# A change to a kernel

A Trainium2 kernel in raw Bass. Each change is traced through the code before it is run; then its result is given, and at the end why.

## The inputs

From the reference program:

~~~python
D_MODEL = 2048
BATCH = 1
SEQ = 256
DEPTH = 1
DEC_BATCH = 8
DEC_SEQ = 8
PAST_LEN = 2048
PAGE_SIZE = 128
HEAD_DIM = 64
ATTN_WIDTH = D_MODEL // 2
N_HEADS_A = ATTN_WIDTH // HEAD_DIM
N_KV_HEADS = 4
GQA = N_HEADS_A // N_KV_HEADS
KV_WIDTH = N_KV_HEADS * HEAD_DIM
CMP_BLOCK = 32
CMP_STRIDE = 16
SEL_BLOCK = 64
SEL_TOPK = 16
WINDOW = 512
SEL_Q_BLOCK = 32
WIN_Q_BLOCK = 128
NUM_BUCKETS = 32
MAX_DISTANCE = 128
SSM_WIDTH = D_MODEL // 4
SSM_GROUP = 16
SSM_GROUPS = SSM_WIDTH // SSM_GROUP
SSM_STATE = 64
GMLP_WIDTH = D_MODEL // 4
GMLP_GROUPS = 4
GMLP_GROUP_DIM = GMLP_WIDTH // GMLP_GROUPS
CHUNK = 128
MIX_WIDTH = ATTN_WIDTH + SSM_WIDTH + GMLP_WIDTH
IN_SPLITS = (ATTN_WIDTH, 6 * KV_WIDTH, 3 * N_HEADS_A, SSM_WIDTH, GMLP_WIDTH, GMLP_WIDTH)
IN_WIDTH = ATTN_WIDTH + 6 * KV_WIDTH + 3 * N_HEADS_A + SSM_WIDTH + 2 * GMLP_WIDTH
MOE_GROUPS = 4
EXPERTS_PER_GROUP = 4
N_EXPERTS = MOE_GROUPS * EXPERTS_PER_GROUP
INNER_TOP_K = 2
D_EXPERT = D_MODEL // 4
EPS = 1e-6
~~~

The reference program's inputs, by name, type and shape:

~~~text
x_prompt: float32 [1, 256, 2048]
x_sample: float32 [8, 8, 2048]
cache_kv_cmp: float32 [160, 1, 128, 4, 2, 64]
cache_kv_sel: float32 [160, 1, 128, 4, 2, 64]
cache_kv_win: float32 [8, 1, 512, 4, 2, 64]
state_ssm_re: float32 [8, 1, 32, 64]
state_ssm_im: float32 [8, 1, 32, 64]
page_table: int32 [8, 16]
rel_bias: float32 [32, 16]
norm_mix: float32 [1, 2048]
w_in: float32 [1, 2048, 4144]
qk_norm: float32 [1, 4, 64]
cmp_pos: float32 [1, 2, 32, 64]
cmp_w1: float32 [1, 2, 2048, 64]
cmp_w2: float32 [1, 2, 64, 64]
ssm_a_re: float32 [1, 32, 64]
ssm_a_im: float32 [1, 32, 64]
ssm_log_dt: float32 [1, 32]
ssm_b_re: float32 [1, 32, 64, 16]
ssm_b_im: float32 [1, 32, 64, 16]
ssm_c_re: float32 [1, 32, 16, 64]
ssm_c_im: float32 [1, 32, 16, 64]
ssm_d: float32 [1, 512]
ssm_glu_w: float32 [1, 512, 512]
ssm_glu_b: float32 [1, 512]
gmlp_norm: float32 [1, 512]
gmlp_ws: float32 [1, 4, 128, 128]
gmlp_bs: float32 [1, 4, 128]
out_norm: float32 [1, 2048]
w_out: float32 [1, 2048, 2048]
norm_ffn: float32 [1, 2048]
router_group_w: float32 [1, 2048, 4]
router_group_b: float32 [1, 4]
router_expert_w: float32 [1, 4, 2048, 4]
router_expert_b: float32 [1, 4, 4]
expert_w1: float32 [1, 16, 2048, 512]
expert_w3: float32 [1, 16, 2048, 512]
expert_w2: float32 [1, 16, 512, 2048]
~~~

## The kernel

This version passes the check below. Parts that the changes do not touch are left out, as marked.

~~~python
from contextlib import ExitStack
import numpy as np
import concourse.bass as bass
from concourse import mybir
F32 = mybir.dt.float32
F32R = mybir.dt.float32r
I32 = mybir.dt.int32
ALU = mybir.AluOpType
ACT = mybir.ActivationFunctionType
AX_X = mybir.AxisListType.X
P = 128
D = 2048
KT = D // P
SEQ, NB, NS = 256, 8, 8
NTS = NB * NS
T = SEQ + NTS
# ... lines 17 to 21 left out
HD, NQ, NKV, G = 64, 16, 4, 4
AW, KVW = 1024, 256
WIN = 512
SELB, TOPK = 64, 16
NBLK = (PAST + NS + SELB - 1) // SELB
NC_S = (PAST - 32) // 16 + 1
NC_P = (SEQ - 32) // 16 + 1
IN_W = 4144
O_Q, O_KV, O_GATE, O_U, O_UG, O_VG = 0, 1024, 2560, 2608, 3120, 3632
SCALE = HD ** -0.5
EPS = 1e-6
NEG = -1e30
D0 = WIN + NS - 1
LB = D0 + SEQ
TRI = 3 * P - 1
# ... lines 37 to 43 left out
def constants():
# ... lines 45 to 79 left out
    at, off = {}, 0
    for k, a in c.items():
        pack[:a.shape[0], off:off + a.shape[1]] = a
        at[k] = (off, a.shape[0], a.shape[1])
# ... lines 84 to 93 left out
def view(ap, *dims):
    return bass.AP(ap.tensor, ap.offset, [list(ap.ap[0])] + [list(d) for d in dims])
def dram(ap, offset, *dims):
    return bass.AP(ap.tensor, offset, [list(d) for d in dims])
class Chain:
    def __init__(self, eng, sem, base=0):
        self.eng, self.sem, self.base, self.n = eng, sem, base, 0
# ... lines 101 to 104 left out
    def wait(self, n=None):
# ... lines 106 to 118 left out
def split_turned_act(act, jobs, tmp, sems, high_T):
    turned, stored, high, low = sems
# ... lines 121 to 125 left out
def split_turned_dve(dve, jobs, bank, tmp, gain, sems, high_T, low_T):
    turned, stored, high, low = sems
# ... lines 128 to 132 left out
    for n, (t, k0) in enumerate(jobs):
        r = ROWS[t]
        dve.wait_ge(turned, n + 1)
        if n >= 2:
            dve.wait_ge(low, n - 1)
        dve.tensor_tensor(tmp[n % 2][:, :, :r], view(bank(n), (P, 4), (1, r)), view(gain(k0), (1, 4), (0, r)), ALU.mult).then_inc(stored, 1)
# ... lines 139 to 141 left out
def phase_norm_in(nc, m, io):
    with ExitStack() as ctx:
# ... lines 144 to 149 left out
        rstd = ctx.enter_context(nc.sbuf_tensor("norm_rstd", [P, 3], F32))
        tps = ctx.enter_context(nc.psum_tensor("norm_tps", [P, 4, 512], F32))
        const_in, feat_in, gain_in = m.sem("const_in"), m.sem("feat_in"), m.sem("gain_in")
        x_in = [m.sem(f"x_in{t}") for t in range(3)]
        eps_set, feat_turned, feat_ready = m.sem("eps_set"), m.sem("feat_turned"), m.sem("feat_ready")
# ... lines 155 to 160 stand in the diff
        C = m.const
        @block.sync
        def _(sp):
            for t in range(3):
# ... lines 165 to 170 stand in the diff
                src = io[name]
                sp.dma_start(frow[o:o + rows, :], dram(src, 0, (P, rows), (1, P))).then_inc(feat_in, 16)
# ... lines 173 to 185 stand in the diff
                dve.reciprocal(rstd[:r, t:t + 1], rms[:r, t:t + 1]).then_inc(rstd_ready, 1)
                dve.wait_ge(rstd_ready, t + 1)
                dve.tensor_scalar(h[:r, t, :], x[:r, t, :], rstd[:r, t:t + 1], None, ALU.mult).then_inc(h_ready, 1)
            dve.wait_ge(feat_ready, 1)
# ... lines 190 to 192 left out
        def _(act):
            act.wait_ge(eps_set, 2)
            for t in range(3):
# ... lines 196 to 201 left out
                act.activation(rms[:r, t:t + 1], ssq[:r, t:t + 1], ACT.Sqrt, bias=m.eps[:r, :], scale=1.0 / D).then_inc(rms_ready, 1)
            split_turned_act(act, jobs, tmp, sems, m.hTh)
        @block.tensor
        def _(pe):
# ... lines 206 to 211 stand in the diff
                pe.wait_ge(h_ready, t + 1)
                if n >= 2:
                    pe.wait_ge(stored, n - 1)
# ... lines 215 to 218 left out
                mm.then_inc(turned, 1)
# ... lines 220 to 273 left out
def stream_act(act, z, copy_out):
# ... lines 275 to 278 left out
    act.sem_inc(z.used, 4)
# ... lines 280 to 285 left out
def phase_project(nc, m, io):
    with ExitStack() as ctx:
        acc = [[ctx.enter_context(nc.psum_tensor(f"proj_acc{c}{t}", [P, 512], F32)) for t in range(3)] for c in range(2)]
        highs = [ctx.enter_context(nc.sbuf_tensor(f"w_in_high{q}", [P, 4, PCH], F32)) for q in range(4)]
        lows = [ctx.enter_context(nc.sbuf_tensor(f"w_in_low{q}", [P, 4, PCH], F32)) for q in range(4)]
        free_v, free_a = m.sem("proj_acc_free_v"), m.sem("proj_acc_free_a")
        second = [ctx.enter_context(nc.sbuf_tensor(f"proj_second{c}", [NTS, PCH], F32)) for c in range(2)]
        z = Stream(m, "proj", NPCH // 2, PCH, io["w_in"], lambda k: m.hTh[:, k, :], lambda k: m.hTl[:, k, :], m.wslot, highs, lows, m.w_in_landed)
# ... lines 294 to 299 stand in the diff
        @block.gpsimd
# ... lines 301 to 306 left out
        def _(dve):
# ... lines 308 to 314 left out
            dve.sem_inc(free_v, 2)
            stream_dve(dve, z, copy_out)
        @block.scalar
        def _(act):
# ... lines 319 to 321 left out
            act.sem_inc(free_a, 2)
# ... lines 323 to 331 left out
def compress_weights(sp, m, io):
    for kv in range(2):
        for half in range(2):
            col = (half ^ kv) * HD
            sp.dma_start(m.w1[:, kv, :, col:col + HD],
                         dram(io["cmp_w1"], (kv * 2048 + half * 1024) * HD, (HD, P), (P * HD, 8), (1, HD))).then_inc(m.cmp_w_in, 16)
# ... lines 338 to 344 stand in the diff
class Sequence:
# ... lines 346 to 362 left out
def phase_compress(nc, m, io):
    kv_flat = NKV * 2 * HD
    with ExitStack() as ctx:
        sb = lambda n, sh: ctx.enter_context(nc.sbuf_tensor(n, sh, F32))
        psm = lambda n, sh: ctx.enter_context(nc.psum_tensor(n, sh, F32))
        xT, late, pre, gel = sb("cmp_xT", [P, 4 * 8 * P]), sb("cmp_late_half", [P, 512]), sb("cmp_pre", [P, 512]), sb("cmp_gelu", [P, 512])
        ksq, kinv = sb("cmp_ksq", [P, 2 * NC_S]), sb("cmp_kinv", [P, 2 * NC_S])
# ... lines 370 to 376 stand in the diff
        turned, stored_v, stored_a = n_("turned"), n_("stored_v"), n_("stored_a")
# ... lines 378 to 384 stand in the diff
        late_rows = (slice(HD, P), slice(0, HD))
        rows = (slice(0, HD), slice(HD, P))
        @block.sync
        def _(sp):
            for t in range(2):
                sp.dma_start(dram(io["p_kv_cmp"], t * P * kv_flat, (kv_flat, P), (1, kv_flat)),
# ... lines 391 to 404 stand in the diff
                sp.dma_start(view(m.cmp_pages[0][:, 0, r2 * HD:], (P, 8), (1, HD)),
                             dram(io["p_kv_cmp"], r2 * 512, (1024, P), (HD, 8), (1, HD))).then_inc(m.p_pages_in, 16)
        @block.gpsimd
        def _(pool):
            for b in range(1, NB):
                if b > 1:
                    pool.wait_ge(turned, seqs[b - 2].end)
                load_compress_pages(pool, m, io, b, 1)
        @block.tensor
        def _(pe):
# ... lines 415 to 418 left out
            def turn(q, kv):
                for g in range(q.tiles):
# ... lines 421 to 425 left out
                    mm.then_inc(turned, 1)
            def turn_heads(q, t):
                r = ROWS[t]
                pe.wait_ge(pairs_ready, t + 1)
                for g in range(4):
# ... lines 431 to 433 left out
                    mm.then_inc(turned, 1)
# ... lines 435 to 456 left out
                mm.then_inc(made, 1)
# ... lines 458 to 467 stand in the diff
                    half = (n // 8) ^ kv
# ... lines 469 to 475 stand in the diff
                    pe.wait_ge(m.p_pages_in, 32)
# ... lines 477 to 491 left out
        def store_turned(eng, copy, q, kv, me, sem):
            for g in range(q.tiles):
                n = q.first[kv] + g
                if n % 2 == me:
                    eng.wait_ge(turned, n + 1)
                    copy(xT[:, g * 512:(g + 1) * 512], tps[:, n % 4, :]).then_inc(sem, 1)
        def store_heads(eng, copy, q, t, me, sem):
            for g in range(4):
                n = q.heads + g
                if n % 2 == me:
                    eng.wait_ge(turned, n + 1)
                    copy(m.qkT[:, 3 * g:3 * g + 3, t * P:t * P + ROWS[t]], view(tps[:, n % 4, :], (P, 3), (1, ROWS[t]))).then_inc(sem, 1)
        @block.vector
        def _(dve):
# ... lines 506 to 526 left out
                dve.scalar_tensor_tensor(out=q.kc, in0=q.kc, scalar=gain, in1=kinv[:, :n], op0=ALU.mult, op1=ALU.mult).then_inc(k_step, 1)
            def head_squares(t):
# ... lines 529 to 536 stand in the diff
                dve.wait_ge(head_sum, t + 1)
            def head_pairs(t):
                r = ROWS[t]
                q = view(m.proj[:r, t, O_Q:], (HD, NQ), (1, HD))
# ... lines 541 to 546 left out
                if t:
                    dve.wait_ge(turned, seqs[HEADS_IN[t - 1]].heads + 4)
                for p in range(2):
                    v.mark(dve.tensor_tensor(view(hw[:r, 8 * p, :], (HD, 2), (2 * HD, G), (1, HD)),
                                             view(m.proj[:r, t, O_Q + p * 512:], (G * HD, 2), (HD, G), (1, HD)),
                                             view(m.qkg[:r, 0, :], (0, 2), (0, G), (1, HD)), ALU.mult))
# ... lines 553 to 560 stand in the diff
                store_turned(dve, dve.tensor_copy, q, 0, 0, stored_v)
                if s == 1:
# ... lines 563 to 630 left out
def phase_prompt_attention(nc, m, io):
    steps = [(t, h) for t in range(2) for h in range(NKV)]
    kv_flat = NKV * 2 * HD
    with ExitStack() as ctx:
        sb = lambda n, sh: ctx.enter_context(nc.sbuf_tensor(n, sh, F32))
        lg = [sb(f"pa_logits{u}", [P, 2, G, 2 * P]) for u in range(2)]
        lc = [sb(f"pa_logits_cmp{u}", [P, G, 16]) for u in range(2)]
        mx, nmx = sb("pa_max", [P, 12]), [sb(f"pa_neg_max{u}", [P, 12]) for u in range(2)]
        den = [sb(f"pa_den{u}", [P, 12]) for u in range(2)]
        rden, ok, fac = sb("pa_rden", [P, 12]), sb("pa_any_key", [P, 4]), sb("pa_fac", [P, 12])
        pT, pTc = sb("pa_pT", [P, 4, 512]), sb("pa_pTc", [NC_P, 512])
        osw, oc = sb("pa_osw", [P, 2, G * HD]), sb("pa_oc", [P, G * HD])
        S = ctx.enter_context(nc.psum_tensor("pa_S", [P, 4, 512], F32))
        X = ctx.enter_context(nc.psum_tensor("pa_X", [P, 512], F32))
        tps = ctx.enter_context(nc.psum_tensor("pa_tps", [P, 2, 512], F32))
        O = ctx.enter_context(nc.psum_tensor("pa_O", [P, 512], F32))
        bias_tri = sb("pa_bias", [P, NQ, 2 * P])
        near = sb("bias_new_keys", [P, NS])
        qz = sb("pa_q_padded", [P, NQ, 2 * P])
        n_ = lambda n: m.sem("pa_" + n)
        q_zeroed, q_padded = n_("q_zeroed"), n_("q_padded")
        tri_in, bias_in, gate_out, gate_in = n_("tri_in"), n_("bias_in"), n_("gate_out"), n_("gate_in")
        logits, logits_read, neg_max, probs = n_("logits"), n_("logits_read"), n_("neg_max"), n_("probs")
        turned, stored, pv, o_read, v_step = n_("turned"), n_("stored"), n_("pv"), n_("o_read"), n_("v_step")
        block = ctx.enter_context(nc.Block())
        def groups(t):
            return [(0, 0)] + [(br, kt) for br in (1, 2) for kt in range(t + 1)]
        first = [0]
        for t, h in steps:
            first.append(first[-1] + len(groups(t)))
        @block.sync
        def _(sp):
            sp.wait_ge(m.rep_out, 16)
            sp.dma_start(bias_tri[:], dram(io["bias_rep"], P - 1, (NQ * TRI - 1, P), (TRI, NQ), (1, 2 * P))).then_inc(tri_in, 16)
            sp.dma_start(io["gate_rows"], m.proj[:NTS, 2, O_GATE:O_GATE + 48]).then_inc(gate_out, 16)
            for i in range(NS):
                to = slice(i, P, NS)
                sp.dma_start(m.bias_win[to, :], dram(io["bias_rows"], NS - 1 - i, (LB, NQ), (1, WIN))).then_inc(bias_in, 16)
                sp.dma_start(near[to, :], dram(io["bias_rows"], D0 - i, (LB, NQ), (1, NS))).then_inc(bias_in, 16)
                sp.dma_start(m.bias_cmp[to, NC_S - 7:], dram(io["bias_rows"], D0 - 97 - i, (LB, NQ), (16, 7))).then_inc(bias_in, 16)
            sp.wait_ge(gate_out, 16)
            for i in range(NS):
                for br in range(3):
                    sp.dma_start(m.gate_s[i:P:NS, br, :],
                                 dram(io["gate_rows"], i * 48 + br * NQ, (1, NQ), (48 * NS, NB))).then_inc(gate_in, 16)
# ... lines 676 to 692 left out
        def _(pe):
            def score(i):
                t, h = steps[i]
# ... lines 696 to 703 stand in the diff
                    for br in range(2):
                        pe.matmul(S[:, br * 2 + g // 2, g % 2 * 256:g % 2 * 256 + (t + 1) * P], q,
                                  m.qkT[:, 8 + br * 2 + p, :(t + 1) * P], start=True, stop=True)
                    mm = pe.matmul(X[:, g * 16:g * 16 + nc_], q, m.kc_p[:, p * NC_P:p * NC_P + nc_], start=True, stop=True)
                mm.then_inc(logits, 1)
            pe.wait_ge(q_padded, 1)
            score(0)
            for i, (t, h) in enumerate(steps):
                nc_ = NC_P if t else 7
                if i + 1 < len(steps):
                    score(i + 1)
                pe.wait_ge(probs, i + 1)
                for j, (br, kt) in enumerate(groups(t)):
                    n = first[i] + j
                    if n >= 2:
                        pe.wait_ge(stored, n - 1)
                    for g in range(G):
                        if br:
                            mm = pe.transpose(tps[:, n % 2, g * P:(g + 1) * P], lg[i % 2][:, br - 1, g, kt * P:(kt + 1) * P], m.const("ident"))
                        else:
# ... lines 724 to 731 stand in the diff
                    pe.matmul(X[:, 256 + g * HD:256 + (g + 1) * HD], pTc[:nc_, g * P:(g + 1) * P],
                              m.vc_p[:nc_, h * HD:(h + 1) * HD], start=True, stop=True)
                    for br in (1, 2):
                        for kt in range(t + 1):
                            v = O_KV + br * kv_flat + h * 2 * HD + HD
                            mm = pe.matmul(O[:, (br - 1) * 256 + g * HD:(br - 1) * 256 + (g + 1) * HD],
                                           pT[:, (br - 1) * 2 + kt, g * P:(g + 1) * P], m.proj[:, kt, v:v + HD],
# ... lines 739 to 741 left out
        def _(dve):
            v = Chain(dve, v_step)
            dve.wait_ge(q_zeroed, 1)
            for hh in range(2):
                rows = slice(hh * HD, hh * HD + HD)
                for p in range(2):
                    c = dve.tensor_copy(qz[rows, (2 * p + hh) * G:(2 * p + hh + 1) * G, :], m.qkT[rows, p * G:(p + 1) * G, :2 * P])
            c.then_inc(q_padded, 1)
            dve.wait_ge(tri_in, 16)
            def logits_and_maxima(i):
                t, h = steps[i]
                nk, nc_ = (t + 1) * P, NC_P if t else 7
                L, Lc = lg[i % 2], lc[i % 2]
                tri = bias_tri[:, h * G, (1 - t) * P:]
                dve.wait_ge(logits, i + 1)
                for br in range(2):
                    v.mark(dve.scalar_tensor_tensor(out=view(L[:, br, 0, :], (2 * P, G), (1, nk)), in0=view(S[:, br * 2, :], (256, G), (1, nk)),
                                                    scalar=SCALE, in1=view(tri, (2 * P, G), (1, nk)), op0=ALU.mult, op1=ALU.add))
                dve.scalar_tensor_tensor(out=Lc[:, :, :nc_], in0=view(X[:], (16, G), (1, nc_)), scalar=SCALE,
                                         in1=view(bias_tri[:, h * G, (1 - t) * P + 31:], (2 * P, G), (16, nc_)),
                                         op0=ALU.mult, op1=ALU.add).then_inc(logits_read, 1)
                v.wait()
                dve.wait_ge(logits_read, i + 1)
                v.mark(dve.tensor_reduce(mx[:, 4:12], view(L[:, 0, 0, :], (2 * P, 2 * G), (1, nk)), AX_X, ALU.max))
                v.link(dve.tensor_reduce(mx[:, 0:4], Lc[:, :, :nc_], AX_X, ALU.max))
                dve.tensor_scalar(nmx[i % 2][:], mx[:], -1.0, None, ALU.mult).then_inc(neg_max, 1)
                dve.wait_ge(neg_max, i + 1)
            logits_and_maxima(0)
            for i, (t, h) in enumerate(steps):
                if i + 1 < len(steps):
# ... lines 772 to 783 left out
                dve.tensor_tensor(o, oc[:], osw[:, 1, :], ALU.add).then_inc(o_read, 1)
                dve.wait_ge(o_read, i + 1)
# ... lines 786 to 790 left out
        def _(pool):
            pool.memset(qz[:], 0.0).then_inc(q_zeroed, 1)
        @block.scalar
        def _(act):
            def exps(i):
                t, h = steps[i]
                nk, nc_ = (t + 1) * P, NC_P if t else 7
                L, Lc = lg[i % 2], lc[i % 2]
                act.wait_ge(neg_max, i + 1)
                for g in range(G):
                    act.activation(Lc[:, g, :nc_], Lc[:, g, :nc_], ACT.Exp, bias=nmx[i % 2][:, g:g + 1], accum_out=den[i % 2][:, g:g + 1])
                    for br in range(2):
                        c = 4 + br * G + g
                        e = act.activation(L[:, br, g, :nk], L[:, br, g, :nk], ACT.Exp, bias=nmx[i % 2][:, c:c + 1], accum_out=den[i % 2][:, c:c + 1])
                e.then_inc(probs, 1)
            exps(0)
            for i, (t, h) in enumerate(steps):
                nc_ = NC_P if t else 7
                for j, (br, kt) in enumerate(groups(t)):
                    n = first[i] + j
                    act.wait_ge(turned, n + 1)
                    if i:
                        act.wait_ge(pv, i)
                    if br:
                        act.copy(pT[:, (br - 1) * 2 + kt, :], tps[:, n % 2, :]).then_inc(stored, 1)
                    else:
                        act.copy(pTc[:nc_, :], tps[:nc_, n % 2, :]).then_inc(stored, 1)
# ... lines 818 to 823 left out
class Turned:
    def __init__(self, order, turned0, v0, a0):
        self.at, self.order = {}, order
# ... lines 827 to 833 left out
    def turned(self, name):
# ... lines 835 to 853 left out
def phase_sample_attention(nc, m, io):
    kv_flat = NKV * 2 * HD
    NK = PAST + NTS
    with ExitStack() as ctx:
        sb = lambda n, sh: ctx.enter_context(nc.sbuf_tensor(n, sh, F32))
# ... lines 859 to 862 left out
        Ls, Lw, Lc = sb("sel_logits", [P, NK]), sb("win_logits", [P, WIN + NTS]), sb("cmp_logits", [P, NC_S])
# ... lines 864 to 868 left out
        psm = lambda n, sh: ctx.enter_context(nc.psum_tensor(n, sh, F32))
        tps, S, X, O = psm("sa_tps", [P, 2, 512]), psm("sa_S", [P, 4, 512]), psm("sa_X", [P, 512]), psm("sa_O", [P, 512])
        n_ = lambda n: m.sem("sa_" + n)
        k_in, v_in, wk_in, wv_in = ((n_(x + "_in"), pool_in) for x, pool_in in zip(("sel_k", "sel_v", "win_k", "win_v"), m.pool_in))
        pages_used, wrows_used = n_("pages_used"), n_("wrows_used")
        q_ready, x_ready, turned, stored_v, stored_a = n_("q_ready"), n_("x_ready"), n_("turned"), n_("stored_v"), n_("stored_a")
# ... lines 875 to 881 left out
        stored = {"v": stored_v, "a": stored_a}
        STEP = len(SA_NOW + SA_NEXT + SA_LAST + SA_CMP)
        KEYS_AT = len(SA_NOW + SA_NEXT)
        def load(eng, half, b, kv, wrows, wsem, rows, sem, free=None):
# ... lines 886 to 896 left out
        def load_keys(eng, half, b, free=None):
# ... lines 898 to 1014 left out
        def copy_turned(eng, copy, g, name):
# ... lines 1016 to 1030 left out
            else:
                lo, w = int(name[1]) * 4, 3 if name == "p3" else 4
# ... lines 1033 to 1189 left out
    sb = lambda n, sh: scope.enter_context(nc.sbuf_tensor(n, sh, F32, side="right"))
# ... lines 1191 to 1205 left out
def phase_s5(nc, m, io):
    with ExitStack() as ctx:
        sb = lambda n, sh: ctx.enter_context(nc.sbuf_tensor(n, sh, F32))
        ldt, braw, craw, h0r, glu, in_done = m.s5_ldt, m.s5_b, m.s5_c, m.s5_h0, m.s5_glu, m.s5_in
# ... lines 1210 to 1223 left out
        tps = ctx.enter_context(nc.psum_tensor("s5_tps", [P, 4, 512], F32))
        yps = ctx.enter_context(nc.psum_tensor("s5_yps", [P, 4, 512], F32))
        n_ = lambda n: m.sem("s5_" + n)
        v_step, a_dt, v_arg, a_sin = n_("v_step"), n_("dt"), n_("arg"), n_("sin")
        bx_ready, turned, stored, x_made, x_stored = n_("bx_ready"), n_("turned"), n_("stored"), n_("x_made"), (n_("x_stored_v"), n_("x_stored_a"))
# ... lines 1229 to 1360 left out
        def _(dve):
# ... lines 1362 to 1429 left out
            while w < CH:
                lo = [pw[:, ri, :, :w] for ri in range(2)]
# ... lines 1432 to 1519 left out
def phase_gmlp(nc, m, io):
    with ExitStack() as ctx:
        sb = lambda n, sh: ctx.enter_context(nc.sbuf_tensor(n, sh, F32))
        ws, gain, in_done = m.gm_w, m.gm_gain, m.gm_in
# ... lines 1524 to 1526 left out
        tps = ctx.enter_context(nc.psum_tensor("gm_tps", [P, 512], F32))
        sps = ctx.enter_context(nc.psum_tensor("gm_sps", [NTS, 64], F32))
        mps = ctx.enter_context(nc.psum_tensor("gm_mix", [P, 3, 512], F32))
        n_ = lambda n: m.sem("gm_" + n)
        gelu, summed, rooted, vn, v_step = n_("gelu"), n_("summed"), n_("rooted"), n_("vn"), n_("v_step")
        turned, wT_ready, spread, wS_ready, mixed = n_("turned"), n_("wT_ready"), n_("spread"), n_("wS_ready"), n_("mixed")
# ... lines 1533 to 1603 left out
def phase_merge(nc, m, io):
    with ExitStack() as ctx:
        sb = lambda n, sh: ctx.enter_context(nc.sbuf_tensor(n, sh, F32))
        junk, ssq, rms, rstd = sb("mg_junk", [P, 1024]), sb("mg_ssq", [P, 6]), sb("mg_rms", [P, 6]), sb("mg_rstd", [P, 6])
        tps = ctx.enter_context(nc.psum_tensor("mg_tps", [P, 2, 512], F32))
        n_ = lambda n: m.sem("mg_" + n)
        summed, rooted, normed, turned, stored, v_step = n_("summed"), n_("rooted"), n_("normed"), n_("turned"), n_("stored"), n_("v_step")
# ... lines 1611 to 1679 left out
def phase_out(nc, m, io):
    NCH = D // 512
    with ExitStack() as ctx:
        sb = lambda n, sh: ctx.enter_context(nc.sbuf_tensor(n, sh, F32))
# ... lines 1684 to 1686 left out
        n_ = lambda n: m.sem("out_" + n)
        free_v, free_a, x_in, step = n_("acc_free_v"), n_("acc_free_a"), n_("x_in"), n_("v_step")
        summed, rooted, main = n_("summed"), n_("rooted"), n_("main_added")
        second = sb("out_second", [NTS, 512])
# ... lines 1691 to 1696 stand in the diff
        def _(sp):
            for t in range(3):
# ... lines 1699 to 1704 stand in the diff
                expert_piece(sp, m, io, 0, n)
# ... lines 1706 to 1709 left out
        def _(dve):
# ... lines 1711 to 1721 left out
            dve.sem_inc(free_v, 2)
# ... lines 1723 to 1732 left out
        def _(act):
# ... lines 1734 to 1737 left out
            act.sem_inc(free_a, 2)
            stream_act(act, z, copy_out)
            act.wait_ge(free_v, 2 + NCH)
            for t in range(3):
# ... lines 1742 to 1744 left out
                act.activation(rms[:r, t:t + 1], ssq[:r, t:t + 1], ACT.Sqrt, bias=m.eps[:r, :], scale=1.0 / D).then_inc(rooted, 1)
# ... lines 1746 to 1752 stand in the diff
        mg, eg, gs, gp = sb("rt_mg", [P, 3]), sb("rt_eg", [P, 3, 4]), sb("rt_gs", [P, 3]), sb("rt_gp", [P, 3])
# ... lines 1754 to 1758 left out
        tps = ctx.enter_context(nc.psum_tensor("rt_tps", [P, 2, 512], F32))
# ... lines 1760 to 1766 stand in the diff
        @block.sync
# ... lines 1768 to 1782 stand in the diff
                for k in range(KT):
                    mm = pe.matmul(lps[:r, t, :20], h2T[:, k, t * P:t * P + r], rw[:, k, :], start=(k == 0), stop=(k == KT - 1))
                mm.then_inc(logits, 1)
            pe.wait_ge(oh_ready, 1)
# ... lines 1787 to 1791 left out
            mm.then_inc(counted, 1)
# ... lines 1793 to 1801 left out
        def _(dve):
# ... lines 1803 to 1806 left out
            for n, (t, k0) in enumerate(jobs):
                dve.wait_ge(turned, n + 1)
# ... lines 1809 to 1891 left out
def phase_moe(nc, m, io):
    with ExitStack() as ctx:
        sb = lambda n, sh: ctx.enter_context(nc.sbuf_tensor(n, sh, F32))
# ... lines 1895 to 1901 left out
        X = m.proj[:, 0, D:2 * D]
# ... lines 1903 to 1905 left out
        n_ = lambda n: m.sem("ex_" + n)
        landed, w_high, w_low = m.ex_landed, m.ex_high, m.ex_low
        free, D_ready, D_turned, DT_ready, g_made, g_ready = n_("slot_free"), n_("D_ready"), n_("D_turned"), n_("DT_ready"), n_("g_made"), n_("g_ready")
# ... lines 1909 to 2080 left out
        def _(dve):
# ... lines 2082 to 2105 left out
            with dve.Fori(0, count(dve)) as w:
                dve.wait_ge(g_made, w + 1)
                dve.tensor_copy(gsl[:], B[:, 1, :NE]).then_inc(g_ready, 1)
                for n in range(CHUNKS):
# ... lines 2110 to 2121 left out
                    if mat == "w3" and n % 4 == 3:
                        dve.wait_ge(silu, w * NE + (e + 1))
                        dve.wait_ge(free, used("w3", e, w))
# ... lines 2125 to 2140 left out
def memory(nc, ctx):
    m = Memory()
    m.pack, at = constants()
    m.sem = nc.alloc_semaphore
    sb = lambda name, shape: ctx.enter_context(nc.sbuf_tensor(name, shape, F32))
    m.cpack = sb("cpack", list(m.pack.shape))
    def const(name):
# ... lines 2148 to 2153 stand in the diff
    m.qkg = sb("qk_gain", [P, 4, HD])
    m.qkcol = sb("qk_gain_col", [P, 4])
    m.ptab = ctx.enter_context(nc.sbuf_tensor("page_ids", [1, NB * NPG], I32))
    m.plan = ctx.enter_context(nc.sbuf_tensor("work_plan", [1, 8], I32))
    m.slot, m.gate4 = sb("token_slots", [P, 3, SLOTS]), sb("token_gates", [P, 3, NE])
    m.out_done, m.p_cmp_out, m.rep_out = m.sem("out_done"), m.sem("p_cmp_out"), m.sem("bias_rep_out")
# ... lines 2160 to 2174 left out
    m.sem = phase_sem
# ... lines 2176 to 2186 left out
    sb = lambda n: scope.enter_context(nc.sbuf_tensor(n, [P, 4, 512], F32, side="right"))
# ... lines 2188 to 2190 left out
        ctx.enter_context(nc.allow_non_contiguous_dma(reason="small tables, and diagonals of the bias row"))
        m = memory(nc, ctx)
        def sb(scope, name, shape):
            return scope.enter_context(nc.sbuf_tensor(name, shape, F32))
# ... lines 2195 to 2203 left out
            m.cmp_w_in, m.p_pages_in = m.sem("cmp_w_in"), m.sem("p_pages_in")
# ... lines 2205 to 2211 left out
            m.qkT = sb(s, "qkT", [P, 12, T])
            with ExitStack() as s2:
                m.kc_p, m.vc_p = sb(s2, "kc_p", [P, 2 * NC_P]), sb(s2, "vc_p", [NC_P, KVW])
# ... lines 2215 to 2239 left out
def kernel(**inputs):
# ... lines 2241 to 2245 left out
    io = {}
# ... lines 2247 to 2249 left out
        io[name] = nc.dram_tensor(name, shape, F32, kind="ExternalOutput").ap()
    io["bias_rows"] = nc.dram_tensor("bias_rows", (NQ, LB), F32).ap()
    io["bias_rep"] = nc.dram_tensor("bias_rep", (P, NQ, TRI), F32).ap()
# ... lines 2253 to 2258 left out
~~~

## The check

Each version is built for the chip and then run in the instruction-level simulator with its race detector on. The run must end, and the outputs must be finite and agree with the reference within bounds. A version can fail by a data race, a semaphore race, a deadlock, NaN or inf, wrong values, a read of memory that it has not written, or a refusal by the build. The simulator fills memory that was never written with NaN and refuses most reads of bytes that still belong to an earlier tile. The race detector takes semaphore waits and drains, with what follows from them, as order. Queue order serves between TensorE's matmuls and transposes, except in the row-tile case below; on another engine it does not order a compute instruction's write after an earlier compute instruction's read, whatever the distance. It also counts as data races, when nothing orders them, two engines on one PSUM bank and 32-partition quadrant, reads included; two matmuls from different row tiles of one tiling mode into one bank and quadrant; and two Pool instructions in which different Q7 cores both read or both write the same 16 partitions, the cores being counted from each operand's start partition. A wait on an engine's compute instruction covers its earlier compute instructions. Most reads of SBUF or PSUM bytes last written under another tensor's name are refused, padding included.

## Change 1, to the kernel above

~~~diff
--- before.py
+++ after.py
@@ -155,6 +155,8 @@
         rms_ready, rstd_ready, h_ready = m.sem("rms_ready"), m.sem("rstd_ready"), m.sem("h_ready")
         turned, stored, ssq_done = m.sem("hT_turned"), m.sem("hT_stored"), m.sem("ssq_done")
         sems = (turned, stored, m.sem("hT_high"), m.sem("hT_low"))
+        brow = ctx.enter_context(nc.sbuf_tensor("bias_row", [NQ, LB], F32))
+        tab_in, bias_done, brow_ready, bias_out = m.sem("tab_in"), m.sem("bias_done"), m.sem("brow_ready"), m.sem("bias_out")
         tmp = [ctx.enter_context(nc.sbuf_tensor(f"hT_tmp{u}", [P, 4, P], F32)) for u in range(2)]
         jobs = [(t, k0) for t in range(3) for k0 in (0, 4, 8, 12)]
         block = ctx.enter_context(nc.Block())
@@ -165,6 +167,7 @@
                 src = dram(io["x_prompt"], t * P * D, (D, P), (1, D)) if t < 2 else dram(io["x_sample"], 0, (D, NTS), (1, D))
                 sp.dma_start(x[:ROWS[t], t, :], src).then_inc(x_in[t], 16)
             sp.dma_start(m.cpack[:], io["cpack"]).then_inc(const_in, 16)
+            sp.dma_start(m.tab[:32, :], io["rel_bias"]).then_inc(tab_in, 16)
             sp.dma_start(m.ptab[:], dram(io["page_table"], 0, (NB * NPG, 1), (1, NB * NPG))).then_inc(gain_in, 16)
             for name, rows in FEAT:
                 o, _ = FEAT_AT[name]
@@ -173,13 +176,19 @@
             for q in range(4):
                 load_piece(sp, io["w_in"], PCH, m.wslot, m.w_in_landed, 0, q)
             sp.dma_start(m.qkg[:], dram(io["qk_norm"], 0, (0, P), (1, 4 * HD))).then_inc(gain_in, 16)
+            sp.wait_ge(brow_ready, 2)
+            sp.dma_start(io["bias_rows"], brow[:]).then_inc(bias_out, 16)
             sp.wait_ge(gain_in, 32)
+            sp.wait_ge(bias_out, 16)
         @block.vector
         def _(dve):
             dve.memset(m.eps[:], EPS).then_inc(eps_set, 1)
             dve.memset(m.tab[32:33, :], 1.0).then_inc(eps_set, 1)
             dve.wait_ge(feat_turned, 1)
             dve.tensor_copy(m.feat[:], tps[:, 0, :NFEAT]).then_inc(feat_ready, 1)
+            dve.wait_ge(bias_done, 1)
+            dve.tensor_copy(brow[:, :512], tps[:NQ, 3, :]).then_inc(brow_ready, 1)
+            dve.tensor_copy(brow[:, 512:], tps[:NQ, 0, P:P + LB - 512]).then_inc(brow_ready, 1)
             for t in range(3):
                 r = ROWS[t]
                 dve.wait_ge(rms_ready, t + 1)
@@ -206,6 +215,10 @@
             pe.wait_ge(const_in, 16)
             pe.wait_ge(feat_in, 16 * len(FEAT))
             pe.transpose(tps[:, 0, :NFEAT], frow[:], C("ident")[:NFEAT, :NFEAT]).then_inc(feat_turned, 1)
+            pe.wait_ge(tab_in, 16)
+            pe.wait_ge(eps_set, 2)
+            pe.matmul(tps[:NQ, 3, :], m.tab[:], C("bias_onehot")[:, :512], start=True, stop=True)
+            pe.matmul(tps[:NQ, 0, P:P + LB - 512], m.tab[:], C("bias_onehot")[:, 512:], start=True, stop=True).then_inc(bias_done, 1)
             for n in range(12):
                 t, q = divmod(n, 4)
                 r = ROWS[t]
@@ -294,6 +307,7 @@
         block = ctx.enter_context(nc.Block())
         @block.sync
         def _(sp):
+            sp.dma_start(io["bias_rep"], dram(io["bias_rows"], D0 - 2 * P + 1, (0, P), (LB, NQ), (1, TRI))).then_inc(m.rep_out, 16)
             stream_load(sp, z)
             load_compress_pages(sp, m, io, 0, 0)
             compress_weights(sp, m, io)
@@ -338,7 +352,6 @@
     sp.dma_start(m.w2[:], dram(io["cmp_w2"], 0, (HD, P), (1, HD))).then_inc(m.cmp_w_in, 16)
     for hh in range(2):
         sp.dma_start(m.qkcol[hh * HD:hh * HD + HD, :], dram(io["qk_norm"], 0, (1, HD), (HD, 4))).then_inc(m.cmp_w_in, 16)
-    sp.dma_start(m.tab[:32, :], io["rel_bias"]).then_inc(m.cmp_w_in, 16)
 NH = NQ + 2 * NKV
 HEADS_IN = (3, 4, 5)
 PROMPT = NB
@@ -370,7 +383,6 @@
         posb = sb("cmp_posb", [P, 1])
         hw = sb("head_work", [P, NH, HD])
         ssq, rms, rstd = sb("head_ssq", [P, 3, NH]), sb("head_rms", [P, 3, NH]), sb("head_rstd", [P, 3, NH])
-        brow = view(hw[:NQ, 0, :], (1, LB))
         tps, zps, kps, vps = psm("cmp_tps", [P, 4, 512]), psm("cmp_zps", [P, 2, 512]), psm("cmp_kps", [P, 512]), psm("cmp_vps", [P, 512])
         n_ = lambda n: m.sem("cmp_" + n)
         pos_done, pos_ready = n_("pos_done"), n_("pos_ready")
@@ -378,7 +390,6 @@
         halves, moved, summed, gelu = n_("halves"), n_("moved"), n_("summed"), n_("gelu")
         made, k_stored, v_stored = n_("made"), n_("k_stored"), n_("v_stored")
         squared, sum_made, rooted, k_step = n_("squared"), n_("sum_made"), n_("rooted"), n_("k_step")
-        bias_done, brow_ready, bias_out = m.sem("bias_done"), m.sem("brow_ready"), m.sem("bias_out")
         head_sum, head_rooted, head_step, pairs_ready = m.sem("head_ssq_done"), m.sem("head_rms_done"), m.sem("head_v_step"), m.sem("head_pairs_ready")
         seqs = [Sequence(s, m) for s in range(NB + 1)]
         block = ctx.enter_context(nc.Block())
@@ -391,14 +402,9 @@
                              m.proj[:, t, O_KV:O_KV + kv_flat]).then_inc(m.p_cmp_out, 16)
             m.store(sp, dram(io["s_kv_cmp"], 0, (kv_flat, NTS), (1, kv_flat)), m.proj[:NTS, 2, O_KV:O_KV + kv_flat])
             load_compress_pages(sp, m, io, 1, 0)
-            sp.wait_ge(brow_ready, 1)
-            sp.dma_start(io["bias_rows"], brow).then_inc(bias_out, 16)
-            sp.wait_ge(bias_out, 16)
             for b in range(2, NB):
                 sp.wait_ge(turned, seqs[b - 2].end)
                 load_compress_pages(sp, m, io, b, 0)
-                if b == 4:
-                    sp.dma_start(io["bias_rep"], dram(io["bias_rows"], D0 - 2 * P + 1, (0, P), (LB, NQ), (1, TRI))).then_inc(m.rep_out, 16)
             sp.wait_ge(m.p_cmp_out, 32)
             sp.wait_ge(turned, seqs[NB - 2].end)
             for r2 in range(2):
@@ -458,10 +464,7 @@
             def key_sums(s, q):
                 pe.wait_ge(squared, s + 1)
                 pe.matmul(kps[:, :2 * q.blocks], m.const("half_ones"), ksq[:, :2 * q.blocks], start=True, stop=True).then_inc(sum_made, 1)
-            pe.wait_ge(m.cmp_w_in, 16 * 8)
-            for lo, hi in ((0, 512), (512, LB)):
-                mm = pe.matmul(zps[:NQ, lo // 512, :hi - lo], m.tab[:], m.const("bias_onehot")[:, lo:hi], start=True, stop=True)
-            mm.then_inc(bias_done, 1)
+            pe.wait_ge(m.cmp_w_in, 16 * 7)
             for kv in range(2):
                 for n in range(16):
                     col = FEAT_AT["cmp_pos"][0] + kv * 16 + n
@@ -469,7 +472,6 @@
                     mm = pe.matmul(kps[kv * HD:kv * HD + HD, 0:1], m.w1[:, kv, n % 8, half * HD:half * HD + HD],
                                    m.feat[:, col:col + 1], start=(n == 0), stop=(n == 15))
             mm.then_inc(pos_done, 1)
-            pe.wait_ge(brow_ready, 1)
             pe.wait_ge(pos_ready, 1)
             for s, q in enumerate(seqs):
                 if s == PROMPT:
@@ -529,8 +531,6 @@
                 r = ROWS[t]
                 q = m.proj[:r, t, O_Q:O_Q + AW]
                 k = view(m.proj[:r, t, O_KV + kv_flat:O_KV + kv_flat + 1], (kv_flat, 2), (2 * HD, NKV), (1, HD))
-                if t == 0:
-                    dve.wait_ge(bias_out, 16)
                 v.mark(dve.tensor_tensor(view(hw[:r, 0, :], (1, AW)), q, q, ALU.mult))
                 v.link(dve.tensor_tensor(view(hw[:r, NQ, :], (NKV * HD, 2), (HD, NKV), (1, HD)), k, k, ALU.mult))
                 dve.tensor_reduce(ssq[:r, t, :], hw[:r], AX_X, ALU.add).then_inc(head_sum, 1)
@@ -553,8 +553,6 @@
                 v.link(dve.tensor_tensor(view(hw[:r, NQ, :], (KVW, 2), (HD, NKV), (1, HD)), k, gain_k, ALU.mult))
                 v.link(dve.tensor_tensor(k, k, gain_k, ALU.mult))
                 dve.sem_inc(pairs_ready, 1)
-            dve.wait_ge(bias_done, 1)
-            dve.tensor_copy(brow, view(zps[:NQ, 0, :], (1, LB))).then_inc(brow_ready, 1)
             dve.wait_ge(pos_done, 1)
             dve.tensor_copy(posb[:], kps[:, 0:1]).then_inc(pos_ready, 1)
             for s, q in enumerate(seqs):
@@ -696,8 +694,6 @@
                 p = h // 2
                 if i:
                     pe.wait_ge(logits_read, i)
-                if i > 1:
-                    pe.wait_ge(o_read, i - 1)
                 nc_ = NC_P if t else 7
                 for g in range(G):
                     q = qz[:, h * G + g, t * P:t * P + P]
@@ -724,8 +720,6 @@
                             mm = pe.transpose(tps[:nc_, n % 2, g * P:(g + 1) * P], lc[i % 2][:, g, :nc_], m.const("ident"))
                     mm.then_inc(turned, 1)
                 pe.wait_ge(stored, first[i + 1])
-                if i + 1 < len(steps):
-                    pe.wait_ge(logits_read, i + 2)
                 if i:
                     pe.wait_ge(o_read, i)
                 for g in range(G):
@@ -1691,6 +1685,7 @@
         z = Stream(m, "out", NCH // 2, 512, io["w_out"], lambda k: cat(m.agTh, m.ssmTh, k), lambda k: cat(m.agTl, m.ssmTl, k), m.ring, m.high, m.low, m.w_out_landed)
         gain_in = n_("gain_in")
         m.ex_landed = [m.sem(f"ex_landed{s}") for s in range(RING)]
+        m.rt_in = m.sem("rt_in")
         m.ex_high, m.ex_low = m.sem("ex_w_high"), m.sem("ex_w_low")
         block = ctx.enter_context(nc.Block())
         @block.sync
@@ -1699,6 +1694,11 @@
                 src = dram(io["x_prompt"], t * P * D, (D, P), (1, D)) if t < 2 else dram(io["x_sample"], 0, (D, NTS), (1, D))
                 sp.dma_start(m.x1[:ROWS[t], t, :], src).then_inc(x_in, 16)
             sp.dma_start(gain[:], dram(io["norm_ffn"], 0, (0, P), (1, D))).then_inc(gain_in, 16)
+            sp.dma_start(m.rt_w[:, :, :4], dram(io["router_group_w"], 0, (4, P), (P * 4, KT), (1, 4))).then_inc(m.rt_in, 16)
+            for g in range(4):
+                sp.dma_start(m.rt_w[:, :, 4 + 4 * g:8 + 4 * g], dram(io["router_expert_w"], g * D * 4, (4, P), (P * 4, KT), (1, 4))).then_inc(m.rt_in, 16)
+            sp.dma_start(m.rt_b[:, :4], dram(io["router_group_b"], 0, (0, P), (1, 4))).then_inc(m.rt_in, 16)
+            sp.dma_start(m.rt_b[:, 4:], dram(io["router_expert_b"], 0, (0, P), (1, 16))).then_inc(m.rt_in, 16)
             stream_load(sp, z)
             for n in range(RING):
                 sp.wait_ge(z.low, 4 * NCH - 3 + n)
@@ -1746,7 +1746,7 @@
 def phase_route(nc, m, io):
     with ExitStack() as ctx:
         sb = lambda n, sh: ctx.enter_context(nc.sbuf_tensor(n, sh, F32))
-        h2T, rw, rb = sb("rt_h2T", [P, KT, T]), sb("rt_w", [P, KT, 20]), sb("rt_b", [P, 20])
+        h2T, rw, rb = sb("rt_h2T", [P, KT, T]), m.rt_w, m.rt_b
         lg, le = sb("rt_lg", [P, 3, 4]), sb("rt_le", [P, 12, 4])
         c1, c2 = sb("rt_c1", [P, 12, 4, 4]), sb("rt_c2", [P, 12, 4, 4])
         rk, oh, sel = sb("rt_rank", [P, 12, 4]), sb("rt_onehot", [P, 3, 4]), sb("rt_sel", [P, 12, 4])
@@ -1760,7 +1760,7 @@
         lps = ctx.enter_context(nc.psum_tensor("rt_lps", [P, 3, 512], F32))
         pps = ctx.enter_context(nc.psum_tensor("rt_pps", [P, 64], F32))
         n_ = lambda n: m.sem("rt_" + n)
-        in_done, turned, stored, logits, oh_ready, counted = n_("in"), n_("turned"), n_("stored"), n_("logits"), n_("oh_ready"), n_("counted")
+        turned, stored, logits, oh_ready, counted = n_("turned"), n_("stored"), n_("logits"), n_("oh_ready"), n_("counted")
         sub_done, exps, v_step = n_("sub_done"), n_("exps"), n_("v_step")
         jobs = [(t, k0) for t in range(3) for k0 in (0, 4, 8, 12)]
         block = ctx.enter_context(nc.Block())
@@ -1768,15 +1768,10 @@
         def _(sp):
             for t in range(3):
                 sp.dma_start(dram(io["h2_rows"], t * P * D, (D, ROWS[t]), (1, D)), m.h2[:ROWS[t], t, :]).then_inc(m.h2_out, 16)
-            sp.dma_start(rw[:, :, :4], dram(io["router_group_w"], 0, (4, P), (P * 4, KT), (1, 4))).then_inc(in_done, 16)
-            for g in range(4):
-                sp.dma_start(rw[:, :, 4 + 4 * g:8 + 4 * g], dram(io["router_expert_w"], g * D * 4, (4, P), (P * 4, KT), (1, 4))).then_inc(in_done, 16)
-            sp.dma_start(rb[:, :4], dram(io["router_group_b"], 0, (0, P), (1, 4))).then_inc(in_done, 16)
-            sp.dma_start(rb[:, 4:], dram(io["router_expert_b"], 0, (0, P), (1, 16))).then_inc(in_done, 16)
         @block.tensor
         def _(pe):
             turn_with_gain_pe(pe, m, lambda t, k: m.h2[:ROWS[t], t, k * P:(k + 1) * P], tps, jobs, lambda e, n: None, turned, stored)
-            pe.wait_ge(in_done, 16 * 7)
+            pe.wait_ge(m.rt_in, 16 * 7)
             for t in range(3):
                 r = ROWS[t]
                 pe.wait_ge(stored, 4 * t + 4)
@@ -2148,6 +2143,8 @@
         off, rows, cols = at[name]
         return m.cpack[:rows, off:off + cols]
     m.const = const
+    free = at["bias_onehot"][0]
+    m.rt_w, m.rt_b = view(m.cpack[:, free:], (20, KT), (1, 20)), m.cpack[:, free + 20 * KT:free + 20 * KT + 20]
     m.feat = sb("feat", [P, NFEAT])
     m.eps = sb("eps", [P, 1])
     m.tab = sb("rel_table", [33, NQ])
~~~

### Trace

1. The hunks in order.
 - phase_norm_in setup: new SBUF `brow` [16, LB] and semaphores tab_in, bias_done, brow_ready, bias_out.
 - norm_in SP: a load of `m.tab[:32]` on tab_in, a store of `brow` to `bias_rows`, a wait on bias_out.
 - norm_in DVE: two copies from `tps` banks 3 and 0 to `brow`, ahead of the row loop.
 - norm_in PE: two matmuls, into bank 3 and into bank 0 columns P onward.
 - phase_project SP: the `bias_rep` DMA moves here, on m.rep_out.
 - compress_weights: the table load goes.
 - phase_compress: the old `brow` view, its semaphores, store, matmuls, copy and waits go; the cmp_w_in count drops from 16*8 to 16*7.
 - phase_prompt_attention PE: `pe.wait_ge(o_read, i - 1)` in score and `pe.wait_ge(logits_read, i + 2)` before the output matmuls go.
 - phase_out: the router loads move here, on m.rt_in.
 - phase_route: `rw, rb` become views; the loads go; the wait is on m.rt_in.
 - memory: `m.rt_w`, `m.rt_b` are laid over the `bias_onehot` columns of cpack.

2. Sizes. D0 = 512 + 8 - 1 = 519 and LB = 519 + 256 = 775. The first matmul writes 512 columns, all of bank 3. The second writes 775 - 512 = 263 columns, 128 to 390 of bank 0. Each is within one 2 KiB bank, as the Trainium skill's PSUM page requires of a matmul output. The feature transpose uses bank 0 columns 0 to NFEAT - 1, with NFEAT at most 128 since it is a partition count of `frow`. The bytes do not overlap.

3. Are the matmul operands written in time? `m.tab[:32]` comes by DMA, covered by `pe.wait_ge(tab_in, 16)`. Row 32 comes by memset, covered by `pe.wait_ge(eps_set, 2)`. The one-hot is in cpack, covered by `pe.wait_ge(const_in, 16)`. All three are ordered. The second matmul starts a group in bank 0 and clears written bits there, but the transpose result is not accumulated onto, and data are kept.

4. Is bank 0 free of other engines when the second matmul runs? The PE list is: transpose into `tps[:, 0, :NFEAT]` with `.then_inc(feat_turned, 1)`; wait tab_in; wait eps_set; matmul to bank 3; matmul to `tps[:NQ, 0, P:P + LB - 512]`. The DVE list is: two memsets on eps_set; `dve.wait_ge(feat_turned, 1)`; `dve.tensor_copy(m.feat[:], tps[:, 0, :NFEAT]).then_inc(feat_ready, 1)`; then `dve.wait_ge(bias_done, 1)`.
 The DVE copy reads bank 0, all quadrants that `m.feat` covers, quadrant 0 among them. The matmul writes bank 0, partitions 0 to 15, quadrant 0. For an order, PE would have to wait on something DVE raises after that copy. eps_set reaches 2 before the copy. tab_in comes from a DMA. feat_ready is raised by the copy, but the printed PE lines between the transpose and the second matmul contain no wait on it. In the other direction, DVE waits on feat_turned only, which the transpose raises before the matmul.
 So the two accesses are unordered. The Trainium skill's PSUM page says that disjoint columns of one bank and quadrant still collide between TensorE and VectorE. The check's detector counts such a pair as a data race. This is a finding, present on the single pass through norm_in.

5. Do the later brow copies hold? They wait on bias_done, raised by the second matmul; PE matmuls complete in program order, so bank 3 is covered too. PE then waits `h_ready >= t + 1` before its transposes, and h_ready is raised on DVE after both copies. Is that an order for the copies' reads? A wait on an engine's compute instruction covers its earlier compute instructions, so yes. SP stores `brow` after `brow_ready >= 2`, which both copies raise. No cycle: bias_done needs tab_in, eps_set, const_in and feat_in, none of which needs DVE beyond its memsets, and the SP waits come after all its loads.

6. bias_rows. SP waits `bias_out >= 16` at the end of norm_in, and the same SP then issues the `bias_rep` DMA in project. The full 16 means landed. Attention waits `m.rep_out >= 16` as before. The order holds.

7. cmp_w_in. Four w1 loads, one w2, two qkcol: 7 in all, so 16*7 matches. The removed `brow_ready` and `bias_out` waits guarded a `zps` and `hw` use that is gone with them.

8. Prompt attention, removed waits. Bank X holds compressed logits in columns 0 to 63 and the branch-0 output in columns 256 to 511. Trip i = 0 on PE: score(0), score(1), wait probs 1, transposes, `stored`, then matmuls into `X[:, 256 + g * HD:...]`. Meanwhile DVE runs logits_and_maxima(1), which reads `view(X[:], (16, G), (1, nc_))` after `logits >= 2`. Is that read before PE's write? The deleted `logits_read >= i + 2`, here 2, gave exactly that. What remains is probs 1, which needs neg_max 1, and stored, from ScalarE, which needs `turned`. None is raised after DVE's read for step 1. At i = 0 there is no o_read wait either. PE's write and DVE's read of X are therefore unordered, in the same quadrants.

9. Middle trip, i = 3. PE waits o_read 3. DVE raises it at the end of its step 2, after logits_and_maxima(3), whereas the read at risk is logits_and_maxima(4). So step 8's pair recurs. At the last trip, i = 7, there is no next score, so only o_read matters and that wait stays.

10. The other deleted wait. score(i) for i = 2 runs in PE's trip 1 after `logits_read >= 2`. DVE raises logits_read 2 in logits_and_maxima(1), before it handles step 0's output. The exact line that reads X's upper half is left out, but `o_read` is raised by the add that takes `oc[:]`, and the deleted wait was for o_read 1. The remaining waits give no order after that output read, so this is very likely another collision on X; the unseen line stops it being certain.

11. Router views. rt_w takes 20*16 = 320 columns and rt_b 20, inside the 775 one-hot columns. They are the same tensor cpack, so the name does not change. The one-hot's reader is now only in norm_in, long before phase_out writes. Seven DMAs raise m.rt_in: 1 + 4 + 2, matching 16*7. Partition step is one cpack row in dim 0, which is legal. No fault here.

12. Space: `brow` adds 3100 bytes a partition in norm_in, and the total cannot be formed from the printed lines.

13. Weighing. No build refusal or deadlock shows. The earliest fault is step 4's: the bank 0 matmul against DVE's feature copy. The X bank pair of step 8 follows in attention. Neither depends on values, and both lack any ordering wait. The forecast is a data race, a PSUM bank conflict, first in phase_norm_in.

Verdict before the run: it fails with a data race (chance of passing: 3 in 100).

### Result

The version failed with a data race.

~~~text
PsumBankConflict: PSUM bank conflict (core 0): DVE READ(norm_tps) and the earlier PE WRITE(norm_tps) both use PSUM bank 0, partitions 0-31, and nothing orders them: the earlier instruction is PE instruction #3 and engine DVE is only synchronized with PE instructions through #1.
Prior Instruction I-205 :  PE Matmult out=[dt.float32@norm_tps_set+128:[[2048, 16], [1, 263]]] in=[dt.float32@cpack_set+768:[[2565, 33], [1, 263]], dt.float32@rel_table_set:[[16, 33], [1, 16]]] start_tensor_calc=True stop_tensor_calc=True tile_size=(64, 32) tile_position=(0, 0)  update:S[bias_done]++1
Current Instruction I-81 : DVE TensorCopy wait:S[feat_turned]>=1 out=[dt.float32@feat_set:[[124, 128], [1, 124]]] in=[dt.float32@norm_tps_set:[[2048, 128], [1, 124]]]  update:S[feat_ready]++1
~~~

## Trying a fix

Step 4 found it: I-81 reads `norm_tps` bank 0 while PE instruction #3, I-205, writes there; DVE knows PE only through #1. PE needs `feat_ready` before that matmul. Steps 8 and 10 name the same slip on X, so both deleted waits return.

~~~diff
--- before.py
+++ after.py
@@ -219,4 +219,5 @@
             pe.wait_ge(eps_set, 2)
             pe.matmul(tps[:NQ, 3, :], m.tab[:], C("bias_onehot")[:, :512], start=True, stop=True)
+            pe.wait_ge(feat_ready, 1)
             pe.matmul(tps[:NQ, 0, P:P + LB - 512], m.tab[:], C("bias_onehot")[:, 512:], start=True, stop=True).then_inc(bias_done, 1)
             for n in range(12):
@@ -695,4 +696,6 @@
                 if i:
                     pe.wait_ge(logits_read, i)
+                if i > 1:
+                    pe.wait_ge(o_read, i - 1)
                 nc_ = NC_P if t else 7
                 for g in range(G):
@@ -721,4 +724,6 @@
                     mm.then_inc(turned, 1)
                 pe.wait_ge(stored, first[i + 1])
+                if i + 1 < len(steps):
+                    pe.wait_ge(logits_read, i + 2)
                 if i:
                     pe.wait_ge(o_read, i)
~~~

The copy that raises `feat_ready` needs only `feat_turned` from the transpose, so the new wait orders the bank without a cycle. The two attention waits stood in the passing version and bring no new deadlock. What remains is a fault hidden behind the first, likeliest in left-out lines: another count on `m.cmp_w_in`, or a use of the router views. The printed counts agree, so passing is more likely. Chance of passing: 86 in 100.

The patched version passed the check.

The run confirms that the three restored or added orders together pass the check; it was not run on a chip. The `feat_ready` wait cures the reported fault and leaves the bank 3 matmul free to overlap the copy. The price is one part of the change, the removal of two attention waits. No run tested them alone, and the need for the `o_read` one rests partly on left-out lines, as step 10 says.

## Why change 1 failed

The rule is that PSUM accesses by two engines are kept apart by bank and 32-partition quadrant. It comes from the check, and the Trainium skill's PSUM page goes by the same unit, so disjoint columns do not help.

Before the change the bias matmuls wrote `zps` in another phase, and the next printed PE wait after the transpose was on `h_ready`, raised on DVE after the copy.

On a chip. A run can be harmed: the PSUM page reports that a TensorE write overlapping a VectorE read raises `PSUM_COLLISION` and returns wrong data. Whether the two would overlap on a chip is not run.

The trace in hindsight. The forecast of the trace was right, and step 4 decided it.

Steps 8 to 10 named further faults on X. The failing run stopped before them, and the patched version restores both waits, so no run showed them. Their DVE order, and step 10's output read, rest partly on left-out lines.

Step 11's claim that only norm_in reads the one-hot also rests on left-out lines. The patched version's pass supports steps 5, 6, 7 and 11 in the simulator, and it answers the space total that step 12 left open.

To carry over. When a matmul is added into free columns of a PSUM bank whose earlier contents another engine copies out, check that waits or drains, with what follows from them, order the two where they share a 32-partition quadrant: for example, PE waits on a semaphore raised by that copy or by a later compute instruction of its engine, or the copy waits for the matmul. Disjoint columns in the same quadrant give no protection.
